# A change to a kernel

A Trainium2 kernel in raw Bass. Each change is traced through the code before it is run; then its result is given, and at the end why.

## The inputs

From the reference program:

~~~python
D_MODEL = 1024
BATCH = 1
SEQ = 512
DEPTH = 2
GRID_W = 64
CTX_LEN = 256
N_MIXERS = 2
N_SSD_LAYERS = (DEPTH + 1) // 2
N_POOL_LAYERS = DEPTH // 2
EPS = 1e-6
SSD_D_INNER = 2 * D_MODEL
SSD_HEAD_DIM = 64
SSD_HEADS = SSD_D_INNER // SSD_HEAD_DIM
SSD_GROUPS = 8
SSD_HPG = SSD_HEADS // SSD_GROUPS
SSD_STATE = 128
SSD_CONV = 5
SSD_CHUNK = 128
SSD_BC_DIM = SSD_GROUPS * SSD_STATE
SSD_CONV_DIM = SSD_D_INNER + 2 * SSD_BC_DIM
SSD_IN_DIM = SSD_D_INNER + SSD_CONV_DIM + 2 * SSD_HEADS
POOL_WINDOWS = (2, 4, 8, 16)
POOL_GROUPS = len(POOL_WINDOWS)
POOL_GROUP_DIM = D_MODEL // POOL_GROUPS
PEER_HEADS = 8
PEER_NKEYS = 128
PEER_EXPERTS = PEER_NKEYS * PEER_NKEYS
PEER_DKEY = 256
PEER_HALF = PEER_DKEY // 2
PEER_TOPK = 16
PEER_BLOCK = 128
kernel_name = 'hybrid_ssd_pool_peer_dit'
~~~

The reference program's inputs, by name, type and shape:

~~~text
x: float32 [1, 512, 1024]
c: float32 [1, 1024]
ctx: float32 [1, 256, 1024]
c_ctx: float32 [1024]
mod_w: float32 [2, 1024, 6144]
mod_b: float32 [2, 6144]
norm_w: float32 [2, 2, 1024]
ssd_in_w: float32 [1, 1024, 6208]
ssd_conv_w: float32 [1, 5, 4096]
ssd_conv_b: float32 [1, 4096]
ssd_dt_bias: float32 [1, 2, 32]
ssd_a_log: float32 [1, 2, 32]
ssd_d: float32 [1, 32]
ssd_norm_w: float32 [1, 2048]
ssd_out_w: float32 [1, 2048, 1024]
pool_w: float32 [1, 4, 256, 256]
pool_scale: float32 [1, 1024]
peer_q_w: float32 [2, 1024, 2048]
peer_keys: float32 [2, 8, 2, 128, 128]
peer_u: float32 [2, 16384, 1024]
peer_v: float32 [2, 16384, 1024]
final_norm_w: float32 [1024]
~~~

## The kernel

This version passes the check below. Parts that the changes do not touch are left out, as marked.

~~~python
from contextlib import ExitStack, contextmanager
import concourse.bass as bass
from concourse import mybir
F32 = mybir.dt.float32
U32 = mybir.dt.uint32
ALU = mybir.AluOpType
ACT = mybir.ActivationFunctionType
AX = mybir.AxisListType
P = 128
D = 1024
KD = D // P
LAT = 4
CTX = 2
TT = LAT + CTX
SEQ = LAT * P
CTX_LEN = CTX * P
GROUPS = 8
HPG = 4
HEADS = GROUPS * HPG
HD = 64
INNER = HEADS * HD
CI = INNER // P
TAPS = 5
# ... lines 24 to 28 left out
SEL = PH * TOPK
NEXP = NKEY * NKEY
RING = 8
# ... lines 32 to 35 left out
ENGINES = 5
UNITS = [("lat", 0), ("lat", 1), ("lat", 2), ("ctx", 0), ("ctx", 1), ("ctx", 2), ("lat", 3),
         ("z", 0), ("z", 1), ("z", 2), ("z", 3)]
# ... lines 39 to 44 stand in the diff
class Counts:
    def __init__(self):
        self.posted, self.taken, self.phases = {}, {}, 0
    @staticmethod
    def add(table, sem, unit):
        entry = table.setdefault(sem.name, [0, 0])
        entry[1] += unit
        return entry[0] + entry[1]
    def post(self, sem, unit=1):
        self.add(self.posted, sem, unit)
        return unit
    def own(self, sem):
        return self.add(self.posted, sem, 0)
    def take(self, sem, unit=1, ahead=0):
        return self.add(self.taken, sem, unit) + ahead
    @contextmanager
    def loop(self, eng, rounds, posts, takes):
        starts = []
        with eng.Fori(0, rounds) as i:
            for table, per in ((self.posted, posts), (self.taken, takes)):
                start = {name: sum(entry) for name, entry in table.items()}
                per = {s.name: k for s, k in per.items()}
                starts.append((table, start, per))
                for name in set(start) | set(per):
                    base, k = start.get(name, 0), per.get(name, 0)
                    table[name] = [i * k + base if k else base, 0]
            yield i
        for table, start, per in starts:
            wrong = {name: entry[1] for name, entry in table.items() if entry[1] != per.get(name, 0)}
            assert not wrong, f"the round adds {wrong}"
            for name in table:
                table[name] = [start.get(name, 0) + rounds * per.get(name, 0), 0]
def hybrid(nc, a, out, layers=2):
    with ExitStack() as ctx:
        def sb(name, shape, dt=F32):
            return ctx.enter_context(nc.sbuf_tensor(name, shape, dt))
        def sem(name):
            return ctx.enter_context(nc.semaphore(name))
        psum = ctx.enter_context(nc.psum_tensor("psum", [P, 8, 512], F32))
        x_res = sb("x_res", [P, LAT, D])
# ... lines 85 to 93 stand in the diff
        nw_row = scr[:, 2048:4096]
        wbuf = sb("wbuf", [P, 2, 4096])
        ident = sb("ident", [P, P])
        ones = sb("ones", [P, P])
        zeros = sb("zeros", [P, P])
        mask_le = sb("mask_le", [P, P])
        mask_ge = sb("mask_ge", [P, P])
        mask_lt = sb("mask_lt", [P, P])
# ... lines 102 to 107 stand in the diff
        w_full = [sem(f"w_full{i}") for i in range(2)]
        w_free = sem("w_free")
        in_x, in_ctx, in_cond, in_modb, in_nw, in_small, in_keys, in_row, in_fin = map(
            sem, ("in_x", "in_ctx", "in_cond", "in_modb", "in_nw", "in_small", "in_keys", "in_row", "in_fin"))
# ... lines 112 to 118 stand in the diff
        pj_ps, pj_ev, conv_done, xs_ready = map(sem, ("pj_ps", "pj_ev", "conv_done", "xs_ready"))
        pe_group, dve_group = sem("pe_group"), sem("dve_group")
        tok_ps, tok_ready, xd_ready, st_ps, st_done = map(
            sem, ("tok_ps", "tok_ready", "xd_ready", "st_ps", "st_done"))
        r_ready, t1_ready, dee_ps, e_ready, cb_ps, m_ready, ce_ready, y_ps, y_ev, sq_ready, yz_ready = map(
            sem, ("r_ready", "t1_ready", "dee_ps", "e_ready", "cb_ps", "m_ready", "ce_ready", "y_ps",
                  "y_ev", "sq_ready", "yz_ready"))
        yn_ready, ysq_ps, ysq_rt, op_ps = map(sem, ("yn_ready", "ysq_ps", "ysq_rt", "op_ps"))
        q_ps, qt_ready, s_ps, s_ev, pl_ps, pl_ev, py_ps, x_ready = map(
            sem, ("q_ps", "qt_ready", "s_ps", "s_ev", "pl_ps", "pl_ev", "py_ps", "x_ready"))
        idx_ready, st_go, u_free, a_dots, gelu_ready, ex_in, ex_ready, w_ready, dg_ready, v_done, y_free = map(
            sem, ("idx_ready", "st_go", "u_free", "a_dots", "gelu_ready", "ex_in", "ex_ready", "w_ready",
                  "dg_ready", "v_done", "y_free"))
        u_full = [sem(f"u_full{i}") for i in range(RING)]
        v_full = [sem(f"v_full{i}") for i in range(RING)]
        stored = sem("stored")
        with ExitStack() as scope:
            def tmp(name, shape, dt=F32):
                return scope.enter_context(nc.sbuf_tensor(name, shape, dt))
            pre_l = tmp("pre_l", [P, 4, SEQ + 2 * HALO])
            pre_c = tmp("pre_c", [P, 3, CTX_LEN + 2 * HALO])
            cv_l = tmp("cv_l", [P, 4, SEQ])
# ... lines 141 to 147 stand in the diff
            dtv = tmp("dtv", [P, TT, 2 * HEADS])
            av = tmp("av", [P, TT, 2 * HEADS])
            ea = tmp("ea", [P, TT, 2 * HEADS])
            wd = tmp("wd", [P, TT, 2 * HEADS])
            alr = tmp("alr", [P, 2 * HEADS])
            dtb = tmp("dtb", [P, 2 * HEADS])
            cw = tmp("cw", [P, GROUPS * 4 * TAPS])
            cbias = tmp("cbias", [P, GROUPS * 4])
# ... lines 156 to 161 stand in the diff
        t1 = scr[:, 3584:4096].rearrange("p (h l) -> p h l", h=HPG)
        xd = scr[:, 0:2560].rearrange("p (s w n) -> p s w n", s=5, w=2)
        n384 = TT * 2 * HEADS
        dt_x, dt_u, dt_z, dt_q, dt_r = (
            big[:, i * n384:(i + 1) * n384].rearrange("p (t h) -> p t h", t=TT) for i in range(5))
        with ExitStack() as scope:
            def tmp2(name, shape, dt=F32):
                return scope.enter_context(nc.sbuf_tensor(name, shape, dt))
# ... lines 170 to 188 left out
            diag = tmp2("diag", [P, RING, P])
# ... lines 190 to 201 left out
        def bc(ap, n):
            return ap.unsqueeze(2).to_broadcast([P, ap.shape[1], n])
        def rep(ap, n):
            return ap.unsqueeze(1).to_broadcast([P, n, ap.shape[1]])
        def rows(ap):
            return ap.unsqueeze(0).to_broadcast([P, ap.shape[0]])
        def meet(eng, n, own):
            for s in own:
                eng.wait_ge(s, n.own(s))
            eng.sem_inc(phase, 1)
            n.phases += 1
            eng.wait_ge(phase, ENGINES * n.phases)
        @block.sync
        def _(sp):
            n = Counts()
# ... lines 217 to 243 stand in the diff
                             (dcol[HD:P, :], a["ssd_d"][1].unsqueeze(0).to_broadcast([HD, CI]))):
# ... lines 245 to 253 stand in the diff
            def peer_loads(layer):
                sp.dma_start(keys, a["keys"][layer]).then_inc(in_keys, 16)
                for m in range(4):
                    weights(m % 2, a["q_w"][layer, m], 4096)
# ... lines 258 to 271 stand in the diff
                peer_loads(1)
            sp.dma_start(nw_row[:, 0:D], rows(a["final_norm_w"])).then_inc(in_fin, 16)
            for t in range(LAT):
                sp.wait_ge(x_ready, n.take(x_ready))
                sp.dma_start(out[t * P:(t + 1) * P, :], h_tok[:, t, :]).then_inc(stored, n.post(stored, 16))
            sp.wait_ge(stored, n.own(stored))
        @block.gpsimd
        def _(pool):
            n = Counts()
            g_ = nc.gpsimd
            def link(ins):
                ins.then_inc(pool_step, n.post(pool_step))
                pool.wait_ge(pool_step, n.own(pool_step))
# ... lines 285 to 296 left out
            with n.loop(pool, GROUPS, {xd_ready: 10, r_ready: 2 * LAT, t1_ready: LAT},
# ... lines 298 to 300 left out
                def spread(c):
                    if c > 0:
                        pool.wait_ge(dee_ps, n.take(dee_ps, 3))
                    for w, mask in ((0, mask_le), (1, mask_ge)):
                        g_.tensor_tensor(out=r1[:, w, :, :],
                                         in0=bc(av[:, CTX + c, bass.ds(g * HPG + w * HEADS, HPG)], P),
                                         in1=rep(mask[:, :], HPG), op=ALU.mult).then_inc(r_ready, n.post(r_ready))
                    if c > 0:
                        pool.wait_ge(m_ready, n.take(m_ready))
                    g_.tensor_tensor(out=t1, in0=bc(dtv[:, CTX + c, bass.ds(g * HPG, HPG)], P),
                                     in1=rep(mask_le[:, :], HPG), op=ALU.mult).then_inc(t1_ready, n.post(t1_ready))
                spread(0)
                for s in range(5):
                    for w, tile in ((0, F_TILES[s]), (1, B_TILES[s])):
                        if s == 0 and w == 0:
                            pool.wait_ge(tok_ready, n.take(tok_ready, TT))
# ... lines 317 to 326 left out
            def gather(table, col, buf, full, free, ahead):
                pool.wait_ge(free, n.take(free, 1, ahead))
                pool.sem_inc(st_go, 1)
                pool.indirect_dma_start(buf, None, table, bass.IndirectOffsetOnAxis(col, 0)).then_inc(
                    full, n.post(full, 16))
            def gathers(layer, first, tiles, do_u, do_v, lag):
                posts = {pool_step: 4 if do_u and do_v else 2}
                takes = {}
# ... lines 335 to 362 left out
        def _(act):
            n = Counts()
            s_ = nc.scalar
            def link(ins):
                ins.then_inc(act_step, n.post(act_step))
                act.wait_ge(act_step, n.own(act_step))
            act.sem_inc(pj_ev, n.post(pj_ev, 3))
# ... lines 370 to 375 stand in the diff
                s_.activation(rms[:, 0:len(tiles)], ssq[:, 0:len(tiles)], ACT.Sqrt, bias=eps[:, 0:1],
                              scale=1.0 / D).then_inc(rms_ready, n.post(rms_ready))
            def transposed(tiles, shift):
# ... lines 379 to 382 left out
                                psum[:, b, :].rearrange("p (k t) -> p k t", k=4)).then_inc(ht_ready, n.post(ht_ready))
            act.wait_ge(in_ctx, 16)
            act.wait_ge(in_x, 16)
# ... lines 386 to 391 stand in the diff
            s_.activation(dt_u, dt_u, ACT.Exp, scale=-1.0).then_inc(dt_exp, n.post(dt_exp))
            act.wait_ge(seg_ps, n.take(seg_ps))
            link(s_.activation(ea[:, :, :], psum[:, 1, 0:n384].rearrange("p (t h) -> p t h", t=TT), ACT.Exp))
            for w in range(2):
                ins = s_.activation(wd[:, :, w * HEADS:(w + 1) * HEADS],
                                    psum[:, 2 + w, 0:n384 // 2].rearrange("p (t h) -> p t h", t=TT), ACT.Exp)
                if w == 0:
                    link(ins)
# ... lines 400 to 406 stand in the diff
                    act.wait_ge(pj_ps, n.take(pj_ps))
                    bank = UNIT_BANKS[unit]
                    if kind == "ctx":
# ... lines 410 to 415 left out
                    s_.activation(dst, src, ACT.Silu if kind == "z" else ACT.Copy).then_inc(pj_ev, n.post(pj_ev))
                def silu(unit):
                    kind, col = UNITS[unit]
                    act.wait_ge(conv_done, n.take(conv_done))
                    buf = cv_c[:, col, :] if kind == "ctx" else cv_l[:, col, :]
                    s_.activation(buf, buf, ACT.Silu).then_inc(xs_ready, n.post(xs_ready))
# ... lines 422 to 427 left out
                for t in range(TT):
                    act.wait_ge(tok_ps, n.take(tok_ps))
                    s_.copy(tok[:, t, :], psum[:, 6 + t % 2, 0:3 * P]).then_inc(tok_ready, n.post(tok_ready))
                silu(CONVS - 1)
                act.wait_ge(dve_group, n.take(dve_group))
                evacuate(7)
                evacuate(8)
                for c in range(LAT):
# ... lines 436 to 441 stand in the diff
                            act.wait_ge(ce_ready, n.take(ce_ready))
                        dst = e_mat if w == 0 else ef[:, w - 1, :, :]
                        s_.activation(dst, psum[:, 3 + w, :].rearrange("p (h l) -> p h l", h=HPG),
                                      ACT.Exp).then_inc(e_ready, n.post(e_ready))
                evacuate(10)
                act.wait_ge(m_ready, n.take(m_ready))
                act.wait_ge(ce_ready, n.take(ce_ready))
                act.wait_ge(yz_ready, n.take(yz_ready))
                s_.activation(z_t[:, :, :], y_t[:, bass.ds(g * 2, 2), :], ACT.Square).then_inc(sq_ready, n.post(sq_ready))
                act.wait_ge(sq_ready, n.own(sq_ready))
                for j in range(2):
                    ins = s_.activation(y_t[:, bass.ds(g * 2 + j, 1), :], y_t[:, bass.ds(g * 2 + j, 1), :], ACT.Copy,
                                        scale=nwcol[:, bass.ds(g * 2 + j, 1)])
# ... lines 455 to 458 left out
            s_.activation(rms[:, 0:LAT], psum[:, 0, 0:LAT], ACT.Sqrt, bias=eps[:, 0:1],
                          scale=1.0 / INNER).then_inc(ysq_rt, n.post(ysq_rt))
            meet(act, n, [ysq_rt])
            def peer(layer):
                norms([(x_res[:, t, :], h_tok[:, t, :]) for t in range(LAT)])
                transposed(LAT, 0)
                def q_copy(s):
                    act.wait_ge(q_ps, n.take(q_ps))
                    s_.copy(q_t[:, s % 2, 0:3 * P], psum[:, 2 + s % 2, 0:3 * P]).then_inc(qt_ready, n.post(qt_ready))
# ... lines 468 to 472 left out
                for m in range(4):
                    act.wait_ge(q_ps, n.take(q_ps))
                    s_.copy(q_0[:, m % 2, :], psum[:, 2 + m % 2, :]).then_inc(qt_ready, n.post(qt_ready))
                    act.wait_ge(s_ps, n.take(s_ps))
                    s_.copy(work[:, m * 512:(m + 1) * 512], psum[:, 4 + m % 2, :]).then_inc(s_ev, n.post(s_ev))
# ... lines 478 to 485 left out
                def exps():
                    act.wait_ge(ex_in, n.take(ex_in))
                    s_.activation(soft_e[:, :, :], soft[:, :, :], ACT.Exp).then_inc(ex_ready, n.post(ex_ready))
                def gelus():
                    act.wait_ge(a_dots, n.take(a_dots))
                    s_.activation(gelu[:, :], dots[:, :], ACT.Gelu_apprx_tanh).then_inc(gelu_ready, n.post(gelu_ready))
                def diags(tile):
                    act.wait_ge(w_ready, n.take(w_ready))
                    with n.loop(act, BATCHES, {dg_ready: RING}, {v_done: RING}) as b:
                        for j in range(RING):
                            act.wait_ge(v_done, n.take(v_done))
                            s_.activation(diag[:, j, :], ident[:, :], ACT.Copy,
                                          scale=wts[:, bass.ds(b * RING + (tile * SEL + j), 1)]).then_inc(
# ... lines 499 to 504 left out
                    if tile < LAT - 1:
                        exps()
                diags(LAT - 1)
# ... lines 508 to 517 stand in the diff
        @block.tensor
        def _(pe):
            n = Counts()
# ... lines 521 to 526 stand in the diff
            def product(dst, lhs, rhs, k):
                for j in range(k):
# ... lines 529 to 544 stand in the diff
                for t in range(tiles):
                    pe.wait_ge(h_ready, n.take(h_ready))
                    for b in range(2):
# ... lines 548 to 558 left out
            pe.wait_ge(w_full[0], n.take(w_full[0], 16))
# ... lines 560 to 563 left out
            pe.wait_ge(w_full[1], n.take(w_full[1], 16))
            pe.wait_ge(dt_ps, n.own(dt_ps))
            pe.sem_inc(w_free, n.post(w_free, 2))
# ... lines 567 to 572 left out
            with n.loop(pe, GROUPS,
# ... lines 574 to 580 left out
                def project(unit):
                    kind, col = UNITS[unit]
                    lo, hi = (0, CTX_LEN) if kind == "ctx" else (CTX_LEN, TT * P)
                    if kind == "z":
                        lo, hi, col = CTX_LEN + col % 2 * 2 * P, CTX_LEN + (col % 2 + 1) * 2 * P, col // 2
                    if unit == 0:
                        pe.wait_ge(w_full[0], n.take(w_full[0], 16))
# ... lines 588 to 636 left out
                def outputs(c):
                    pe.wait_ge(m_ready, n.take(m_ready))
                    pe.wait_ge(ce_ready, n.take(ce_ready))
                    bank = (6, 1)[c % 2]
                    if c >= 2:
                        pe.wait_ge(y_ev, n.take(y_ev))
                    for r in range(HPG):
                        half, pair = r % 2, r // 2
                        dst = psum[half * HD:(half + 1) * HD, bank, pair * P:(pair + 1) * P]
                        cols = slice(r * HD, (r + 1) * HD)
# ... lines 647 to 683 left out
            def peer(layer):
# ... lines 685 to 702 left out
                def first_queries(m):
                    w = wbuf[:, m % 2, :].rearrange("p (k m) -> p k m", k=KD)
                    pe.wait_ge(w_full[m % 2], n.take(w_full[m % 2], 16))
# ... lines 706 to 709 left out
                    pe.wait_ge(q_ps, n.own(q_ps))
                    pe.sem_inc(w_free, n.post(w_free))
# ... lines 712 to 725 left out
                with n.loop(pe, 2, {q_ps: 8, w_free: 2, s_ps: 8},
                            {w_full[0]: 16, w_full[1]: 16, qt_ready: 8, s_ev: 8}) as i:
                    for s in range(8):
                        if s % 4 == 0:
                            pe.wait_ge(w_full[s // 4], n.take(w_full[s // 4], 16))
# ... lines 731 to 735 left out
                for tile in range(LAT):
# ... lines 737 to 739 left out
                    with n.loop(pe, BATCHES, {v_done: RING},
                                {dg_ready: RING, **{s: 16 for s in v_full}}) as b:
                        for j in range(RING):
                            pe.wait_ge(v_full[j], n.take(v_full[j], 16))
                            pe.wait_ge(dg_ready, n.take(dg_ready))
                            for h in range(2):
                                ins = mm(psum[:, h, :], diag[:, j, :], v_buf[j][:, h * 512:(h + 1) * 512],
                                         start=False, stop=True, skip_group_check=True)
                            ins.then_inc(v_done, n.post(v_done))
# ... lines 749 to 771 stand in the diff
                    for gi in range(PGROUPS):
                        for c in range(2):
                            ins = mm(psum[:, 2 * t + gi // 2, (gi % 2) * 256:(gi % 2 + 1) * 256],
# ... lines 775 to 777 left out
                pe.wait_ge(py_ps, n.own(py_ps))
                pe.wait_ge(w_full[1], n.take(w_full[1], 16))
                pe.sem_inc(w_free, n.post(w_free, 2))
# ... lines 781 to 783 left out
        def _(dve):
            n = Counts()
            v_ = nc.vector
            def step(ins):
                ins.then_inc(dve_step, n.post(dve_step))
            def link(ins):
                step(ins)
                dve.wait_ge(dve_step, n.own(dve_step))
            def tt(o, i0, i1, op):
                return v_.tensor_tensor(out=o, in0=i0, in1=i1, op=op)
            def stt(o, i0, s, i1, op0, op1):
                return v_.scalar_tensor_tensor(out=o, in0=i0, scalar=s, in1=i1, op0=op0, op1=op1)
            dve.sem_inc(mod_ev, n.post(mod_ev, 2))
# ... lines 797 to 823 stand in the diff
                for c, (src, arow, brow, dst) in enumerate(tiles):
                    link(stt(dst, src, rinv[:, c:c + 1], arow, ALU.mult, ALU.mult))
# ... lines 826 to 838 stand in the diff
            dve.wait_ge(dt_ps, n.take(dt_ps))
            dve.wait_ge(h_ready, n.own(h_ready))
            link(tt(dt_x, psum[:, 2, 0:n384].rearrange("p (t h) -> p t h", t=TT), rep(dtb[:, :], TT), ALU.add))
            stt(dt_u, dt_x, -1.0, dt_x, ALU.mult, ALU.max).then_inc(dt_abs, n.post(dt_abs))
# ... lines 843 to 853 left out
            stt(av[:, :, :], dtv[:, :, :], -1.0, rep(alr[:, :], TT), ALU.mult, ALU.mult).then_inc(
                a_ready, n.post(a_ready))
            dve.wait_ge(seg_exp, n.take(seg_exp))
# ... lines 857 to 868 stand in the diff
                    width = CTX_LEN if kind == "ctx" else SEQ
                    src, dst = (pre_c, cv_c[:, j, :]) if kind == "ctx" else (pre_l, cv_l[:, j, :])
                    def weight(tap):
# ... lines 872 to 874 left out
                    for tap in range(1, TAPS):
                        ins = stt(dst, src[:, j, tap:tap + width], weight(tap), dst, ALU.mult, ALU.add)
                        if tap < TAPS - 1:
# ... lines 878 to 883 stand in the diff
                    for w, tile in ((0, F_TILES[s]), (1, B_TILES[s])):
                        new = psum[:, ST_BANKS[s], w * 256:(w + 1) * 256]
                        if s == 0:
                            dst = st_tmp[:, w, 0, :]
                            link(v_.tensor_copy(dst, new))
                        else:
# ... lines 890 to 895 left out
                            if s == 4 and w == 1:
                                ins.then_inc(st_done, n.post(st_done))
# ... lines 898 to 900 left out
                dve.wait_ge(st_done, n.own(st_done))
                dve.wait_ge(xs_ready, n.take(xs_ready, CONVS))
                def prepare(c):
# ... lines 904 to 912 left out
                    tt(m_ce[:, b, 0, :, :], m_ce[:, b, 0, :, :], rep(psum[:, (7, 2)[b], 0:P], HPG),
                       ALU.mult).then_inc(m_ready, n.post(m_ready))
                    link(tt(m_ce[:, b, 1, :, :], ef[:, 0, :, :], rep(cv_l[:, 3, c * P:(c + 1) * P], HPG), ALU.mult))
                    tt(m_ce[:, b, 2, :, :], ef[:, 1, :, :], rep(cv_l[:, 3, c * P:(c + 1) * P], HPG),
                       ALU.mult).then_inc(ce_ready, n.post(ce_ready))
                def finish(c):
                    dve.wait_ge(y_ps, n.take(y_ps))
# ... lines 920 to 935 left out
                both = y_t[:, bass.ds(g * 2, 2), :]
# ... lines 937 to 951 left out
            def peer(layer):
# ... lines 953 to 1019 left out
                def add_experts(tile):
# ... lines 1021 to 1029 left out
                    dve.wait_ge(y_free, n.own(y_free))
# ... lines 1031 to 1037 left out
                for tile in range(LAT):
                    for b in range(BATCHES):
                        for j in range(RING):
                            col = b * RING + j
                            dve.wait_ge(u_full[j], n.take(u_full[j], 16))
                            v_.tensor_tensor_reduce(out=u_buf[j], in0=u_buf[j], in1=h_tok[:, tile, :], scale=1.0,
                                                    scalar=0.0, op0=ALU.mult, op1=ALU.add,
                                                    accum_out=dots[:, col:col + 1]).then_inc(u_free, n.post(u_free))
                        if tile < LAT - 1:
# ... lines 1047 to 1052 stand in the diff
                    dve.wait_ge(w_ready, n.own(w_ready))
                    if tile > 0:
                        add_experts(tile - 1)
                    if tile < LAT - 1:
                        soft_out()
                add_experts(LAT - 1)
# ... lines 1059 to 1072 stand in the diff
                        o = slice(h * 512, (h + 1) * 512)
                        link(tt(scr[:, o], psum[:, 2 * t + h, :], mod_row[:, 2 * D + h * 512:2 * D + (h + 1) * 512],
                                ALU.mult))
# ... lines 1076 to 1078 left out
            dve.wait_ge(in_fin, 16)
            dve.wait_ge(rms_ready, n.take(rms_ready))
            link(v_.reciprocal(rinv[:, 0:LAT], rms[:, 0:LAT]))
# ... lines 1082 to 1088 stand in the diff
    import numpy as np
    def line(count, k):
        lo = k // 2
        hi = k - 1 - lo
# ... lines 1093 to 1101 left out
def kernel(x, c, ctx, c_ctx, mod_w, mod_b, norm_w, ssd_in_w, ssd_conv_w, ssd_conv_b, ssd_dt_bias,
# ... lines 1103 to 1108 left out
    def cols(w, blocks, width):
        k = w.shape[0] // P
        return w.reshape(k, P, blocks, width).transpose(2, 1, 0, 3).reshape(blocks, P, k * width)
    in_w = _np.asarray(ssd_in_w)[0]
    z_w, x_w, b_w, c_w, dt_w = _np.split(in_w, [INNER, 2 * INNER, 2 * INNER + D, 2 * INNER + 2 * D], axis=1)
# ... lines 1114 to 1122 left out
        return _np.concatenate([xx, bb, cc], axis=2).transpose(3, 1, 2, 0).reshape(P, -1)
    mod_w = _np.asarray(mod_w)
    q_w = _np.asarray(peer_q_w)
# ... lines 1126 to 1132 stand in the diff
        "dt_bias": _np.asarray(ssd_dt_bias).reshape(-1), "a_log": _np.asarray(ssd_a_log).reshape(-1),
        "ssd_d": _np.asarray(ssd_d).reshape(CI, 2).T, "ssd_norm_w": _np.asarray(ssd_norm_w).reshape(CI, P).T,
        "out_w": _np.asarray(ssd_out_w)[0].reshape(4, 4, P, D).transpose(0, 2, 1, 3).reshape(4, P, 4 * D),
# ... lines 1136 to 1153 left out
~~~

## The check

Each version is built for the chip and then run in the instruction-level simulator with its race detector on. The run must end, and the outputs must be finite and agree with the reference within bounds. A version can fail by a data race, a semaphore race, a deadlock, NaN or inf, wrong values, a read of memory that it has not written, or a refusal by the build. The simulator fills memory that was never written with NaN and refuses most reads of bytes that still belong to an earlier tile.

## Change 1, to the kernel above

~~~diff
--- before.py
+++ after.py
@@ -39,6 +39,9 @@
 UNIT_BANKS = (0, 1, 2, 0, 1, 2, 0, 1, 2, 2, 0)
 CONVS = 7
 NU = len(UNITS)
+MOD_BLOCKS = 6 * D // 512
+MOD_COLS = 6 * D // P
+MOD_PER = MOD_COLS // GROUPS
 ST_BANKS = (0, 1, 5, 6, 7)
 F_TILES, B_TILES = (0, 1, 2, 3, 4), (1, 0, 5, 4, 3)
 SERIES = 9
@@ -85,9 +88,10 @@
         big = sb("big", [P, 8192])
         h_tok = big[:, 0:TT * D].rearrange("p (t d) -> p t d", t=TT)
         mod_ctx = big[:, TT * D:8192]
-        cond_rep = big[:, 0:2 * D].rearrange("p (s k m) -> p s k m", s=2, k=KD)
+        cond_rep = big[:, 0:D].rearrange("p (k m) -> p k m", k=KD)
         y_t = big[:, :].rearrange("p (k t) -> p k t", k=CI)
         h_t = sb("h_t", [P, KD, TT * P])
+        mod_acc = h_t
         mod_row = sb("mod_row", [P, 6 * D])
         scr = sb("scr", [P, 4096])
         x_ctx = scr[:, 0:CTX * D].rearrange("p (t d) -> p t d", t=CTX)
@@ -102,6 +106,8 @@
         mask_gt = sb("mask_gt", [P, P])
         cond = sb("cond", [P, 2, KD])
         eps = sb("eps", [P, 1])
+        mod_col = sb("mod_col", [P, MOD_COLS])
+        mod_six = sb("mod_six", [P, MOD_PER])
         ssq = sb("ssq", [P, 8])
         rms = sb("rms", [P, 8])
         rinv = sb("rinv", [P, 8])
@@ -112,7 +118,10 @@
         phase = sem("phase")
         dve_step, act_step, pool_step, pe_step = map(sem, ("dve_step", "act_step", "pool_step", "pe_step"))
         masks_ready, cond_ready, rep_ready = map(sem, ("masks_ready", "cond_ready", "rep_ready"))
-        mod_ps, mod_ev = sem("mod_ps"), sem("mod_ev")
+        mod_acc_ready, mod_ps, mod_ev = map(sem, ("mod_acc_ready", "mod_ps", "mod_ev"))
+        mw_full, mw_free = [sem(f"mw_full{i}") for i in range(2)], sem("mw_free")
+        in_crow, crow_ready, u_used, row_dg, row_ps, row_ev = map(
+            sem, ("in_crow", "crow_ready", "u_used", "row_dg", "row_ps", "row_ev"))
         rms_ready, h_ready, tr_ps, ht_ready = map(sem, ("rms_ready", "h_ready", "tr_ps", "ht_ready"))
         dt_ps, dt_abs, dt_exp, a_ready, seg_ps, seg_exp, dec_ready = map(
             sem, ("dt_ps", "dt_abs", "dt_exp", "a_ready", "seg_ps", "seg_exp", "dec_ready"))
@@ -141,7 +150,6 @@
             cv_c = tmp("cv_c", [P, 3, CTX_LEN])
             z_t = tmp("z_t", [P, 2, SEQ])
             tok = tmp("tok", [P, TT, 3 * P])
-            st_tmp = tmp("st_tmp", [P, 2, 2, HPG * HD])
             r1 = tmp("r1", [P, 2, HPG, P])
             ef = tmp("ef", [P, 2, HPG, P])
             tw = tmp("tw", [P, HPG, P])
@@ -156,6 +164,9 @@
             dcol = tmp("dcol", [P, CI])
             nwcol = tmp("nwcol", [P, CI])
             sqacc = tmp("sqacc", [P, SEQ])
+            c_row = tmp("c_row", [P, D])
+        st_tmp = ef[:, :, :, :].rearrange("p w (b h) l -> p w b (h l)", b=2)
+        mw_buf = [wbuf[:, 1, (2 + j) * D:(3 + j) * D] for j in range(2)]
         s_in = mod_row[:, 0:2 * D].rearrange("p (w c n) -> p w c n", w=2, c=LAT)
         m_ce = scr[:, 0:3072].rearrange("p (b s h l) -> p b s h l", b=2, s=3, h=HPG)
         e_mat = scr[:, 3072:3584].rearrange("p (h l) -> p h l", h=HPG)
@@ -217,27 +228,33 @@
             def weights(b, src, cols):
                 sp.wait_ge(w_free, n.take(w_free))
                 sp.dma_start(wbuf[:, b, 0:cols], src).then_inc(w_full[b], n.post(w_full[b], 16))
-            def layer_rows(layer):
-                for r in range(6):
+            def bias_rows(layer, lo, hi):
+                for r in range(lo, hi):
                     sp.dma_start(mod_row[:, r * D:(r + 1) * D],
                                  rows(a["mod_b"][layer, r * D:(r + 1) * D])).then_inc(in_modb, 16)
+            def norm_rows(layer):
                 for r in range(2):
                     sp.dma_start(nw_row[:, r * D:(r + 1) * D], rows(a["norm_w"][layer, r])).then_inc(in_nw, 16)
-            def mod_weights(layer, first, pairs):
-                with n.loop(sp, pairs, {w_full[0]: 16, w_full[1]: 16}, {w_free: 2}) as i:
-                    for e in range(2):
-                        weights(e, a["mod_w"][layer, i * 2 + (first + e)], 4096)
+            def mod_columns(g, lo, hi):
+                for k in range(lo, hi):
+                    sp.wait_ge(mw_free, n.take(mw_free))
+                    sp.dma_start(mw_buf[k % 2], a["mod_wt"][g * MOD_PER + k]).then_inc(
+                        mw_full[k % 2], n.post(mw_full[k % 2], 16))
             for s, name in enumerate(("c", "c_ctx")):
                 sp.dma_start(cond[:, s, :], a[name]).then_inc(in_cond, 16)
             for e in range(2):
-                weights(e, a["mod_w"][0, e], 4096)
-            layer_rows(0)
+                weights(e, a["mod_w"][e], 4096)
+            bias_rows(0, 0, 6)
+            norm_rows(0)
             for r in range(2):
                 sp.dma_start(mod_ctx[:, r * D:(r + 1) * D],
                              rows(a["mod_b"][0, r * D:(r + 1) * D])).then_inc(in_modb, 16)
             sp.dma_start(x_ctx, a["ctx"].rearrange("(t p) d -> p t d", p=P)).then_inc(in_ctx, 16)
             sp.dma_start(x_res[:, :, :], a["x"].rearrange("(t p) d -> p t d", p=P)).then_inc(in_x, 16)
-            mod_weights(0, 2, 5)
+            with n.loop(sp, MOD_BLOCKS // 2 - 1, {w_full[0]: 16, w_full[1]: 16}, {w_free: 2}) as i:
+                for e in range(2):
+                    weights(e, a["mod_w"][i * 2 + (2 + e)], 4096)
+            sp.dma_start(c_row[:, :], rows(a["c_row"])).then_inc(in_crow, 16)
             for dst, src in ((cw[:, :], a["conv_w"]), (cbias[:, :], a["conv_b"]), (nwcol[:, :], a["ssd_norm_w"]),
                              (alr[:, :], rows(a["a_log"])), (dtb[:, :], rows(a["dt_bias"])),
                              (dcol[0:HD, :], a["ssd_d"][0].unsqueeze(0).to_broadcast([HD, CI])),
@@ -245,9 +262,13 @@
                 sp.dma_start(dst, src).then_inc(in_small, 16)
             weights(0, a["dt_w"], KD * 2 * HEADS)
             weights(1, a["dt_w"], KD * 2 * HEADS)
-            with n.loop(sp, GROUPS, {w_full[0]: 16, w_full[1]: 16}, {w_free: 2}) as g:
+            with n.loop(sp, GROUPS, {w_full[0]: 16, w_full[1]: 16, **{s: 8 * MOD_PER for s in mw_full}},
+                        {w_free: 2, mw_free: MOD_PER}) as g:
                 weights(0, a["xbc_w"][g], 4096)
+                mod_columns(g, 0, 2)
                 weights(1, a["z_w"][g], 2048)
+                mod_columns(g, 2, MOD_PER)
+            sp.wait_ge(mw_free, n.take(mw_free, 2))
             for m in range(4):
                 weights(m % 2, a["out_w"][m], 4096)
             meet(sp, n, [])
@@ -258,14 +279,17 @@
                 with n.loop(sp, 2, {w_full[0]: 16, w_full[1]: 16}, {w_free: 2}) as i:
                     for e in range(2):
                         weights(e, a["q_w"][layer, i * 2 + e], 4096)
+                sp.wait_ge(u_used, n.take(u_used))
+                if layer == 0:
+                    bias_rows(1, 0, 5)
+                    norm_rows(1)
+                    for m in range(2):
+                        weights(m, a["pool_m"][m], 4096)
                 meet(sp, n, [])
             peer_loads(0)
             if layers == 2:
-                layer_rows(1)
+                bias_rows(1, 5, 6)
                 sp.dma_start(y_tmp, rows(a["pool_scale"])).then_inc(in_row, 16)
-                mod_weights(1, 0, 6)
-                for m in range(2):
-                    weights(m, a["pool_m"][m], 4096)
                 weights(0, a["pool_w"], 2048)
                 weights(1, a["pool_w"], 2048)
                 meet(sp, n, [])
@@ -370,6 +394,14 @@
             act.wait_ge(in_cond, 32)
             s_.activation(cond[:, :, :], cond[:, :, :], ACT.Silu).then_inc(cond_ready, n.post(cond_ready))
             act.wait_ge(masks_ready, 1)
+            def diagonals(rounds, first):
+                with n.loop(act, rounds, {row_dg: 8}, {row_ps: 2}) as i:
+                    for j in range(8):
+                        if j % 4 == 0:
+                            act.wait_ge(row_ps, n.take(row_ps))
+                        s_.activation(diag[:, j, :], ident[:, :], ACT.Copy,
+                                      scale=mod_col[:, bass.ds(i * 8 + (4 * first + j), 1)]).then_inc(
+                            row_dg, n.post(row_dg))
             def norms(tiles):
                 for c, (src, dump) in enumerate(tiles):
                     link(s_.activation(dump, src, ACT.Square, accum_out=ssq[:, c:c + 1]))
@@ -386,6 +418,8 @@
             norms([(x_ctx[:, t, :], h_tok[:, CTX, :]) for t in range(CTX)] +
                   [(x_res[:, t, :], h_tok[:, CTX, :]) for t in range(LAT)])
             transposed(TT, 0)
+            act.wait_ge(in_crow, 16)
+            s_.activation(c_row[:, :], c_row[:, :], ACT.Silu).then_inc(crow_ready, n.post(crow_ready))
             act.wait_ge(in_small, 7 * 16)
             link(s_.activation(alr[:, :], alr[:, :], ACT.Exp))
             act.wait_ge(dt_abs, n.take(dt_abs))
@@ -400,7 +434,7 @@
             ins.then_inc(seg_exp, n.post(seg_exp))
             with n.loop(act, GROUPS, {pj_ev: NU, xs_ready: CONVS, tok_ready: TT,
                                       e_ready: 3 * LAT, sq_ready: 1, act_step: 1, yn_ready: 1},
-                        {pj_ps: NU, conv_done: CONVS, tok_ps: TT, dee_ps: 3 * LAT, m_ready: LAT, ce_ready: LAT,
+                        {pj_ps: NU, conv_done: CONVS, tok_ps: TT, st_done: 1, dee_ps: 3 * LAT, m_ready: LAT, ce_ready: LAT,
                          yz_ready: 1, dve_group: 1}) as g:
                 def evacuate(unit):
                     kind, col = UNITS[unit]
@@ -436,6 +470,8 @@
                     for w in range(3):
                         if c == 0 and w == 2:
                             evacuate(9)
+                        if c == 0 and w == 1:
+                            act.wait_ge(st_done, n.take(st_done))
                         act.wait_ge(dee_ps, n.take(dee_ps))
                         if c > 0 and w == 0:
                             act.wait_ge(m_ready, n.take(m_ready))
@@ -508,10 +544,12 @@
                 meet(act, n, [dg_ready])
             peer(0)
             if layers == 2:
+                diagonals(2, 0)
                 norms([(x_res[:, t, :], h_tok[:, CTX, :]) for t in range(LAT)])
+                diagonals(4, 4)
                 for k in range(KD):
                     act.wait_ge(pl_ps, n.take(pl_ps))
-                    s_.copy(h_t[:, k, 0:SEQ], psum[:, k % 4, :]).then_inc(pl_ev, n.post(pl_ev))
+                    s_.copy(h_t[:, k, 0:SEQ], psum[:, 4 + k % 4, :]).then_inc(pl_ev, n.post(pl_ev))
                 meet(act, n, [pl_ev])
                 peer(1)
             norms([(x_res[:, t, :], h_tok[:, t, :]) for t in range(LAT)])
@@ -521,6 +559,7 @@
             mm = nc.tensor.matmul
             pe.sem_inc(w_free, n.post(w_free, 2))
             pe.sem_inc(v_done, n.post(v_done, RING))
+            pe.sem_inc(row_ps, n.post(row_ps, 2))
             pe.sem_inc(pe_group, n.post(pe_group))
             pe.wait_ge(masks_ready, 1)
             pe.wait_ge(rep_ready, 1)
@@ -529,16 +568,21 @@
                     ins = mm(dst, lhs(j), rhs(j), start=(j == 0), stop=(j == k - 1))
                 return ins
             def mod_blocks(pairs, both):
-                per = 4 if both else 2
-                with n.loop(pe, pairs, {mod_ps: per, w_free: 2}, {mod_ev: per, w_full[0]: 16, w_full[1]: 16}) as i:
+                per, shared = (4, 2) if both else (2, 1)
+                with n.loop(pe, pairs, {mod_ps: per, w_free: 2},
+                            {mod_ev: per, mod_acc_ready: shared, w_full[0]: 16, w_full[1]: 16}) as i:
                     for e in range(2):
                         w = wbuf[:, e, :].rearrange("p (k m) -> p k m", k=KD)
                         pe.wait_ge(w_full[e], n.take(w_full[e], 16))
-                        for s in range(2 if both else 1):
+                        if both or e == 0:
                             pe.wait_ge(mod_ev, n.take(mod_ev))
-                            bank = 2 * e + s
-                            ins = product(psum[:, bank, :], lambda k: cond_rep[:, s, k, :], lambda k: w[:, k, :], KD)
-                            ins.then_inc(mod_ps, n.post(mod_ps))
+                            product(psum[:, 2 * e, :], lambda k: cond_rep[:, k, :], lambda k: w[:, k, :],
+                                    KD).then_inc(mod_ps, n.post(mod_ps))
+                        if both or e == 1:
+                            pe.wait_ge(mod_ev, n.take(mod_ev))
+                            pe.wait_ge(mod_acc_ready, n.take(mod_acc_ready))
+                            mm(psum[:, 2 * e + 1, :], ones[:, :], mod_acc[:, e, 0:512], start=True,
+                               stop=True).then_inc(mod_ps, n.post(mod_ps))
                         pe.wait_ge(mod_ps, n.own(mod_ps))
                         pe.sem_inc(w_free, n.post(w_free))
             def transposes(tiles, shift=0):
@@ -749,23 +793,30 @@
                 meet(pe, n, [v_done])
             peer(0)
             if layers == 2:
-                pe.wait_ge(rep_ready, 2)
-                mod_blocks(6, False)
+                for b in range(MOD_BLOCKS):
+                    pe.wait_ge(row_dg, n.take(row_dg, 4))
+                    if b >= 8:
+                        pe.wait_ge(row_ev, n.take(row_ev))
+                    mm(psum[:, b % 8, :], ones[:, :], diag[:, b % 2 * 4:b % 2 * 4 + 4, :], start=True,
+                       stop=True).then_inc(row_ps, n.post(row_ps))
                 pe.wait_ge(h_ready, n.take(h_ready, LAT))
                 for k in range(KD):
                     gidx, m = k // 2, k // 4
                     if k % 4 == 0:
                         pe.wait_ge(w_full[m], n.take(w_full[m], 16))
-                    if k >= 4:
+                    if k < 4:
+                        pe.wait_ge(row_ev, n.take(row_ev))
+                    else:
                         pe.wait_ge(pl_ev, n.take(pl_ev))
                     w = wbuf[:, m, :].rearrange("p (g t n) -> p g t n", g=2, t=LAT)
-                    ins = product(psum[:, k % 4, :], lambda t: h_tok[:, t, k * P:(k + 1) * P],
+                    ins = product(psum[:, 4 + k % 4, :], lambda t: h_tok[:, t, k * P:(k + 1) * P],
                                   lambda t: w[:, gidx % 2, t, :], LAT)
                     ins.then_inc(pl_ps, n.post(pl_ps))
                     if k % 4 == 3:
                         pe.wait_ge(pl_ps, n.own(pl_ps))
                         pe.sem_inc(w_free, n.post(w_free))
                 pe.wait_ge(pl_ev, n.take(pl_ev, 4))
+                pe.wait_ge(row_ev, n.take(row_ev, 4))
                 w = wbuf[:, 0, 0:2048].rearrange("p (g c n) -> p g c n", g=PGROUPS, c=2)
                 pe.wait_ge(w_full[0], n.take(w_full[0], 16))
                 for t in range(LAT):
@@ -797,27 +848,47 @@
             dve.sem_inc(dve_group, n.post(dve_group))
             dve.sem_inc(u_free, n.post(u_free, RING))
             dve.sem_inc(y_free, n.post(y_free))
-            def replicate(s_count, last=True):
-                for s in range(s_count):
-                    ins = v_.tensor_copy(cond_rep[:, s, :, :], bc(cond[:, s, :], P))
-                    if s < s_count - 1:
-                        link(ins)
-                ins.then_inc(rep_ready, n.post(rep_ready))
+            dve.sem_inc(mw_free, n.post(mw_free, 2))
+            def replicate():
+                v_.tensor_copy(cond_rep, bc(cond[:, 0, :], P)).then_inc(rep_ready, n.post(rep_ready))
                 dve.wait_ge(rep_ready, n.own(rep_ready))
             def mod_rows(pairs, first, both):
-                per = 4 if both else 2
-                with n.loop(dve, pairs, {mod_ev: per}, {mod_ps: per}) as i:
-                    for e in range(2):
-                        for s in range(2 if both else 1):
-                            dve.wait_ge(mod_ps, n.take(mod_ps))
-                            row = (mod_ctx if s else mod_row)[:, bass.ds(i * 1024 + (first + e) * 512, 512)]
-                            tt(row, row, psum[:, 2 * e + s, :], ALU.add).then_inc(mod_ev, n.post(mod_ev))
+                per, shared = (4, 2) if both else (2, 1)
+                def accumulate(e, s):
+                    w = wbuf[:, e, :].rearrange("p (k m) -> p k m", k=KD)
+                    acc = mod_acc[:, e, 0:512]
+                    dve.wait_ge(w_full[e], n.take(w_full[e], 16))
+                    link(v_.tensor_scalar(acc, w[:, 0, :], cond[:, s, 0:1], None, ALU.mult))
+                    for k in range(1, KD):
+                        ins = stt(acc, w[:, k, :], cond[:, s, k:k + 1], acc, ALU.mult, ALU.add)
+                        if k < KD - 1:
+                            link(ins)
+                        else:
+                            ins.then_inc(mod_acc_ready, n.post(mod_acc_ready))
+                def add_block(i, e, s, bank):
+                    dve.wait_ge(mod_ps, n.take(mod_ps))
+                    to = (mod_ctx if s else mod_row)[:, bass.ds(i * 1024 + (first + e) * 512, 512)]
+                    tt(to, to, psum[:, bank, :], ALU.add).then_inc(mod_ev, n.post(mod_ev))
+                posts = {mod_ev: per, mod_acc_ready: shared, dve_step: shared * (KD - 1)}
+                takes = {mod_ps: per, w_full[1]: 16}
+                if both:
+                    takes[w_full[0]] = 16
+                with n.loop(dve, pairs, posts, takes) as i:
+                    if both:
+                        for e in range(2):
+                            accumulate(e, 1)
+                            add_block(i, e, 0, 2 * e)
+                            add_block(i, e, 1, 2 * e + 1)
+                    else:
+                        accumulate(1, 0)
+                        add_block(i, 0, 0, 0)
+                        add_block(i, 1, 0, 3)
                 dve.wait_ge(mod_ev, n.own(mod_ev))
             def row(r):
                 return mod_row[:, r * D:(r + 1) * D]
-            def scale_rows():
-                for r, k in ((1, 0), (4, 1)):
-                    link(stt(row(r), row(r), 1.0, nw_row[:, k * D:(k + 1) * D], ALU.add, ALU.mult))
+            def scale_row(sub):
+                r = row(1 + 3 * sub)
+                link(stt(r, r, 1.0, nw_row[:, sub * D:(sub + 1) * D], ALU.add, ALU.mult))
             def modulated(tiles):
                 dve.wait_ge(rms_ready, n.take(rms_ready))
                 link(v_.reciprocal(rinv[:, 0:len(tiles)], rms[:, 0:len(tiles)]))
@@ -826,13 +897,14 @@
                     tt(dst, dst, brow, ALU.add).then_inc(h_ready, n.post(h_ready))
             dve.wait_ge(cond_ready, n.take(cond_ready))
             dve.wait_ge(masks_ready, 1)
-            replicate(2)
+            replicate()
             dve.wait_ge(in_modb, 8 * 16)
             mod_rows(2, 0, True)
             mod_rows(4, 4, False)
             dve.wait_ge(in_nw, 2 * 16)
             link(stt(mod_ctx[:, D:2 * D], mod_ctx[:, D:2 * D], 1.0, nw_row[:, 0:D], ALU.add, ALU.mult))
-            scale_rows()
+            scale_row(0)
+            scale_row(1)
             modulated([(x_ctx[:, t, :], mod_ctx[:, D:2 * D], mod_ctx[:, 0:D], h_tok[:, t, :]) for t in range(CTX)] +
                       [(x_res[:, t, :], row(1), row(0), h_tok[:, CTX + t, :]) for t in range(LAT)])
             dve.wait_ge(in_small, 7 * 16)
@@ -857,12 +929,21 @@
             link(v_.memset(sqacc[:, :], 0.0))
             tt(wd[:, :, :], wd[:, :, :], dtv[:, :, :], ALU.mult).then_inc(dec_ready, n.post(dec_ready))
             dve.wait_ge(dec_ready, n.own(dec_ready))
-            steps = CONVS * (TAPS - 1) + 17 + LAT * 7 + 1
-            with n.loop(dve, GROUPS, {dve_step: steps, conv_done: CONVS, st_done: 1, m_ready: LAT, ce_ready: LAT,
+            dve.wait_ge(crow_ready, n.take(crow_ready))
+            steps = CONVS * (TAPS - 1) + 17 + LAT * 7 + 2
+            with n.loop(dve, GROUPS, {dve_step: steps, mw_free: MOD_PER, conv_done: CONVS, st_done: 1, m_ready: LAT, ce_ready: LAT,
                                       y_ev: LAT, yz_ready: 1, dve_group: 1},
                         {pj_ev: NU, pe_group: 1, st_ps: 1, t1_ready: LAT, e_ready: 3 * LAT, cb_ps: LAT,
-                         y_ps: LAT, xs_ready: CONVS, sq_ready: 1}) as g:
+                         y_ps: LAT, xs_ready: CONVS, sq_ready: 1, **{s: 8 * MOD_PER for s in mw_full}}) as g:
+                def mod_column(k):
+                    buf = mw_buf[k % 2]
+                    dve.wait_ge(mw_full[k % 2], n.take(mw_full[k % 2], 16))
+                    v_.tensor_tensor_reduce(out=buf, in0=buf, in1=c_row[:, :], scale=1.0, scalar=0.0, op0=ALU.mult,
+                                            op1=ALU.add, accum_out=mod_six[:, k:k + 1]).then_inc(
+                        mw_free, n.post(mw_free))
                 dve.wait_ge(pe_group, n.take(pe_group))
+                for k in range(MOD_PER // 2):
+                    mod_column(k)
                 for k in range(CONVS):
                     dve.wait_ge(pj_ev, n.take(pj_ev, 1, 3))
                     kind, j = UNITS[k]
@@ -878,6 +959,10 @@
                             link(ins)
                         else:
                             ins.then_inc(conv_done, n.post(conv_done))
+                    if k < MOD_PER // 2:
+                        mod_column(MOD_PER // 2 + k)
+                dve.wait_ge(mw_free, n.own(mw_free))
+                link(v_.tensor_copy(mod_col[:, bass.ds(g * MOD_PER, MOD_PER)], mod_six[:, :]))
                 dve.wait_ge(st_ps, n.take(st_ps))
                 where = {}
                 for s in range(5):
@@ -1047,6 +1132,8 @@
                             piece(tile + 1, b)
                     dve.wait_ge(u_free, n.own(u_free))
                     dve.sem_inc(a_dots, n.post(a_dots))
+                    if tile == LAT - 1:
+                        dve.sem_inc(u_used, n.post(u_used))
                     dve.wait_ge(gelu_ready, n.take(gelu_ready))
                     tt(wts[:, tile * SEL:(tile + 1) * SEL], gelu[:, :], gate[:, :], ALU.mult).then_inc(
                         w_ready, n.post(w_ready))
@@ -1059,14 +1146,21 @@
                 meet(dve, n, [dve_step])
             peer(0)
             if layers == 2:
-                replicate(1)
+                def add_rows(lo, hi):
+                    for b in range(lo, hi):
+                        dve.wait_ge(row_ps, n.take(row_ps, 1, 2))
+                        to = mod_row[:, b * 512:(b + 1) * 512]
+                        tt(to, to, psum[:, b % 8, :], ALU.add).then_inc(row_ev, n.post(row_ev))
+                    dve.wait_ge(row_ev, n.own(row_ev))
                 dve.wait_ge(in_modb, 14 * 16)
-                mod_rows(6, 0, False)
                 dve.wait_ge(in_nw, 4 * 16)
-                scale_rows()
+                add_rows(0, 4)
+                scale_row(0)
+                modulated([(x_res[:, t, :], row(1), row(0), h_tok[:, t, :]) for t in range(LAT)])
+                add_rows(4, MOD_BLOCKS)
+                scale_row(1)
                 dve.wait_ge(in_row, 16)
                 link(tt(row(2), row(2), y_tmp, ALU.mult))
-                modulated([(x_res[:, t, :], row(1), row(0), h_tok[:, t, :]) for t in range(LAT)])
                 dve.wait_ge(py_ps, n.take(py_ps))
                 for t in range(LAT):
                     for h in range(2):
@@ -1082,7 +1176,7 @@
             for t in range(LAT):
                 stt(h_tok[:, t, :], x_res[:, t, :], rinv[:, t:t + 1], nw_row[:, 0:D], ALU.mult,
                     ALU.mult).then_inc(x_ready, n.post(x_ready))
-_ORDER = ("x", "c", "ctx", "c_ctx", "mod_w", "mod_b", "norm_w", "xbc_w", "z_w", "dt_w", "conv_w", "conv_b",
+_ORDER = ("x", "c", "ctx", "c_ctx", "c_row", "mod_w", "mod_wt", "mod_b", "norm_w", "xbc_w", "z_w", "dt_w", "conv_w", "conv_b",
           "dt_bias", "a_log", "ssd_d", "ssd_norm_w", "out_w", "pool_w", "pool_m", "pool_scale", "q_w", "keys",
           "u", "v", "final_norm_w")
 def pool_matrices(rows=8, width=64, windows=(2, 4, 8, 16)):
@@ -1126,7 +1220,8 @@
     arrays = {
         "x": _np.asarray(x)[0], "ctx": _np.asarray(ctx)[0],
         "c": _np.asarray(c).reshape(KD, P).T, "c_ctx": _np.asarray(c_ctx).reshape(KD, P).T,
-        "mod_w": _np.stack([cols(mod_w[i], 12, 512) for i in range(2)]),
+        "c_row": _np.asarray(c).reshape(-1), "mod_w": cols(mod_w[0], MOD_BLOCKS, 512),
+        "mod_wt": mod_w[1].T.reshape(MOD_COLS, P, D),
         "mod_b": mod_b, "norm_w": norm_w,
         "xbc_w": xbc, "z_w": cols(z_w, GROUPS, 2 * P), "dt_w": cols(dt_w, 1, 2 * HEADS)[0],
         "conv_w": channels(_np.asarray(ssd_conv_w)[0]), "conv_b": channels(ssd_conv_b),
~~~

### Trace

1. The hunks in diff order.
   - Constants: MOD_BLOCKS 12, MOD_COLS 48, MOD_PER 6.
   - `cond_rep` shrinks to `big[:, 0:D]`; `mod_acc = h_t`.
   - New persistent `mod_col` and `mod_six`; ten new semaphores.
   - `st_tmp` becomes a view of `ef`; `c_row` is new; `mw_buf` is `wbuf[:, 1, 2048:4096]` in two halves.
   - SP: split row loads, `mod_columns`, and early loads behind `u_used`.
   - Act: `diagonals`, Silu of `c_row`, a `st_done` wait, pool copies from banks 4-7.
   - PE: `mod_blocks` through `mod_acc`, the row matmuls, pool banks 4-7.
   - DVE: `accumulate`, `mod_column`, `u_used`, `add_rows`, and the reordered pool phase.
   - Host: `c_row`, `mod_w` for layer 0 only, `mod_wt`.

2. Space. `c_row` adds 4096 bytes per partition and the removed `st_tmp` held 2*2*256*4 = 4096. `mod_col` and `mod_six` add 192 + 24 bytes. Growth is small and no total can be formed.

3. `mod_blocks(…, True)`. Does DVE overwrite `mod_acc[:, e]` while PE reads it? DVE runs `accumulate(0,1)`, then two `add_block` calls; the second waits on `mod_ps` for bank 1, the matmul that read `mod_acc[:, 0]`. The next write to that slot is a trip later, so it is ordered. Banks: `mod_ev` starts at 2, so at most two products are outstanding. Bank 2 needs bank 0 evacuated, and bank 0 of the next trip needs three evacuations. DVE and PE never share a bank.

4. `mod_blocks(…, False)`. PE writes bank 0 at e=0 and bank 3 at e=1; DVE reads 0 and then 3. At most one other block is outstanding, so each bank is evacuated before reuse. `dve_step` per accumulate: one link for k=0 and six for k=1..6, which is KD-1 = 7. The k=7 instruction posts `mod_acc_ready`. All declared loop counts agree.

5. Can SP reload `wbuf[:, e]` under DVE's reads? PE posts `w_free` after `mod_ps`, and the `mod_acc` matmul waits on `mod_acc_ready`, which follows DVE's last read. With `both` false DVE reads only `wbuf[:, 1]` and takes only `w_full[1]`. Arithmetic: a ones matmul sums the 128 partitions into every row, the same value as the replicated product. The s=1 vector goes to `mod_ctx`, and s=0 to bank 3.

6. `h_t` as `mod_acc`: Act first writes it in `transposed`, behind `tr_ps`, `h_ready` and DVE's final `mod_ev` wait, hence after the last `mod_ps`. The `cond_rep` bytes lie below the norm dump at `h_tok[:, CTX, :]`.

7. `mw_buf` first trip. SP writes `wbuf[:, 1, 2048:4096]` after `weights(1, a["dt_w"])`, load 14, which needs 12 releases plus the initial 2; all twelve modulation blocks are released. The dt weights fill columns 0:512 and z weights 0:2048, so the ranges are disjoint. `c_row` is written by DMA (`in_crow`), put through Silu by Act (`crow_ready`), and awaited by DVE before the loop.

8. `mw_free` counts. DVE posts 2 first. In trip 0 columns 0 and 1 load at once, column 2 needs 3 (column 0 consumed), column 5 needs 6. Trip 1 column 0 needs 7, column 1 needs 8. Trip 7 ends at 48, and the closing take of 2 reaches 50 = 2 + 48. So `out_w` finds both halves consumed. Each `mw_full` gains three times 16 = 48 per trip, the declared `8 * MOD_PER`.

9. Could this hang? In trip 1 DVE needs column 2 before its convolutions; SP loads it after z weights, which need z of group 0 released. DVE reaches group 1 only after finishing group 0 with z, whose last projection lies earlier. Column 5 needs column 3, consumed after the first convolution of the same group, which needs only the loaded xbc weights. No cycle appears.

10. `mod_six` to `mod_col`: DVE waits on `mw_free` at its own count, then copies with `link`. That is the one added step, matching `+ 2`. The next group's writes follow the link. `mod_wt[g*6+k]` holds rows (g*6+k)*128+p, so `mod_col[p, c]` is output c*128+p.

11. `st_tmp` over `ef`. Act writes `ef` first at c=0, w=1, behind the new `st_done` wait; `st_done` is posted on the last state instruction. The previous group's `ef` readers shown are on DVE, and PE's outputs through `y_ps` follow `ce_ready`. Does the earlier wait block PE? Act now evacuates unit 9 after `st_done`. The states use banks 0, 1, 5, 6, 7, whereas unit 9 is bank 2; units 7 and 8 are evacuated before. PE's order there is left out; nothing printed makes states need unit 9.

12. Early loads behind `u_used`. DVE posts it at tile 3 after `u_free` reaches its own count, so every u product has landed. SP then writes `mod_row[:, 0:5D]`, `nw_row` and both `wbuf` halves, while v gathers and `add_experts` continue. Which buffers hold v is left out. Row 5, the gate, is deferred until after the meet. The pool_m loads still take `w_free`. `in_modb`: 8 + 5 + 1 = 14.

13. Row rebuild. Act block b waits `row_ps` at b+1 with 2 posted initially, so block b-2's matmul is done before its half of `diag` is rewritten. Columns: the first call covers 0..15, the second 16..47; 48 posts equal twelve takes of 4. The ones matmul puts `mod_col[n, 4b+j]` at column j*128+n, in the right order. DVE takes `row_ps` with 2 ahead, so block b needs b+3. A [P, 4, 128] moving operand gives 512 columns, one bank.

14. Bank reuse. Blocks 8..11 take `row_ev` 1..4 for banks 0..3. Pool k=0..3 takes 5..8, thus blocks 4..7 in banks 4..7 are evacuated. k=4..7 takes `pl_ev`. Before the final products, four `pl_ev` and four `row_ev` make 12, freeing banks 0..3. Progress: Act's norms sit between the diagonals and wait on nothing from DVE; `add_rows(0, 4)` needs only blocks 0..3, and `modulated` follows `rms_ready`. No cycle.

15. Reordering on DVE: is `y_tmp` overwritten by `modulated`, which now precedes its read? The old version loaded `y_tmp` alongside the mod rows, norm rows and weights, and after the meet had `replicate` write `big[:, 0:2*D]` and Act dump into slot 2, all before `y_tmp` was read. Slot 3 is read by the expert dots of the last tile; the exact address is left out. Row 1 is scaled after block 3, and row 4 after block 11, each linked.

16. Forecast. Counts and banks agree throughout, and no printed fault appears. The riskiest access is SP's early write over `mod_row`, `nw_row` and `wbuf` in the last expert tile; `sp.wait_ge(u_used, n.take(u_used))` is the line that closes it for the u buffers, with v's placement unseen. A pass is expected.

Verdict before the run: it passes the check (chance of passing: 80 in 100).

### Result

The version passed the check.

## Why change 1 passed

A near version failed with a data race:

~~~text
RaceCondition: Single-core race (core 0)
WRITE(ef) without proper synchronization with prior op READ(ef) which is DVE instruction #169, but this WRITE is only synchronized with DVE instructions through #165.
Prior Instruction I-6896 : DVE TensorTensor out=[dt.float32@ef_set+256:[[1024, 128], [1, 256]]] in=[dt.float32@ef_set:[[1024, 128], [1, 256]], dt.float32@ea_set:R[DVE_tmp_6901][[384, 128], [1, 4], [0, 64]]] op=AluOpType.mult  update:S[dve_step]++1
[cut]
~~~

From that version to this one:

~~~diff
--- before.py
+++ after.py
@@ -166,5 +166,5 @@
             sqacc = tmp("sqacc", [P, SEQ])
             c_row = tmp("c_row", [P, D])
-        st_tmp = ef[:, :, :, :].rearrange("p w h (a l) -> p w (h a l)", a=1).rearrange("p w (b n) -> p w b n", b=2)
+        st_tmp = ef[:, :, :, :].rearrange("p w (b h) l -> p w b (h l)", b=2)
         mw_buf = [wbuf[:, 1, (2 + j) * D:(3 + j) * D] for j in range(2)]
         s_in = mod_row[:, 0:2 * D].rearrange("p (w c n) -> p w c n", w=2, c=LAT)
@@ -435,5 +435,5 @@
             with n.loop(act, GROUPS, {pj_ev: NU, xs_ready: CONVS, tok_ready: TT,
                                       e_ready: 3 * LAT, sq_ready: 1, act_step: 1, yn_ready: 1},
-                        {pj_ps: NU, conv_done: CONVS, tok_ps: TT, dee_ps: 3 * LAT, m_ready: LAT, ce_ready: LAT,
+                        {pj_ps: NU, conv_done: CONVS, tok_ps: TT, st_done: 1, dee_ps: 3 * LAT, m_ready: LAT, ce_ready: LAT,
                          yz_ready: 1, dve_group: 1}) as g:
                 def evacuate(unit):
@@ -471,4 +471,6 @@
                         if c == 0 and w == 2:
                             evacuate(9)
+                        if c == 0 and w == 1:
+                            act.wait_ge(st_done, n.take(st_done))
                         act.wait_ge(dee_ps, n.take(dee_ps))
                         if c > 0 and w == 0:
~~~

The change frees `st_tmp` as a buffer and makes it a view of `ef`. DVE now keeps running states in the bytes that Act fills with decay factors: `dst = e_mat if w == 0 else ef[:, w - 1, :, :]` makes c = 0, w = 1 the first such write of a group. The Exp itself waits on `dee_ps`, a PE count, which does not mean that the state steps have ended.

`act.wait_ge(st_done, n.take(st_done))` at `c == 0 and w == 1` closes this: `st_done` is posted by the state instruction at `s == 4 and w == 1`. The loop's takes gain `st_done: 1` to match.

The near version has the same aliasing, with a differently spelled view, but neither the wait nor the take. Its message names a DVE TensorTensor that reads `ef` from offset 0 over 256 elements, multiplies by `ea` and writes `ef_set+256`: a state step over `st_tmp`. The unnamed WRITE is ordered only with DVE through #165, while the read is #169. That writer is likely Act's first Exp into `ef`. The rule is the message's: a write must be synchronized with the earlier read of the same bytes. The code shows which line supplies it. The passing kernel before the change was protected by the separate `st_tmp` tensor.

The trace in hindsight. The forecast was right, and step 11 decides it: it finds the aliasing, the first Act write at c=0, w=1, and the `st_done` wait. Step 16 ranks the `u_used` loads as the riskiest access instead; the run shows the `ef` reuse to be what broke nearby.

Step 15 is false in "had `replicate` write `big[:, 0:2*D]`": the old call was `replicate(1)`, which copies only `cond_rep[:, 0, :, :]`, KD*P = 8*128 = 1024 = D columns.

Steps 11, 12 and 15 rested on left-out lines: PE's order around the states, the placement of the v buffers, and the address of `y_tmp`. The pass settles these doubts for the simulator's schedule and race detector; a chip was not run.

To carry over. When a change turns a separate scratch tensor into a view of a buffer that another engine fills later in the same loop trip, find that engine's first write and check that it waits for the last use of the scratch, with the loop's declared takes matching.
